# A change to a kernel

A Trainium2 kernel in raw Bass. Each change is traced through the code before it is run; then its result is given, and at the end why.

## The inputs

From the reference program:

~~~python
D_MODEL = 2048
BATCH = 1
SEQ = 256
DEPTH = 1
CHUNK = 64
EPS = 1e-6
S5_GROUPS = 32
S5_GROUP_DIM = 16
S5_WIDTH = S5_GROUPS * S5_GROUP_DIM
S5_STATE = 64
S5_DT_MIN = 1e-3
S5_DT_MAX = 1e-1
HG_HEADS = 6
HG_DK = 128
HG_DV = 128
HG_KEY_WIDTH = HG_HEADS * HG_DK
HG_WIDTH = HG_HEADS * HG_DV
ML_HEADS = 4
ML_DH = 192
ML_WIDTH = ML_HEADS * ML_DH
ML_CONV = 4
MIX_WIDTH = S5_WIDTH + HG_WIDTH + ML_WIDTH
N_BRANCH = 3
FFN_DIM = 5632
FFN_CONV = 3
IN_WIDTHS = (S5_WIDTH,
             HG_KEY_WIDTH, HG_KEY_WIDTH,
             HG_WIDTH, HG_WIDTH,
             ML_WIDTH, ML_WIDTH, ML_WIDTH,
             ML_HEADS, ML_HEADS,
             N_BRANCH * D_MODEL)
IN_TOTAL = 12040
_first_inputs = first_inputs
_narrow_inputs = first_inputs
MLA_HEADS = 8
Q_LORA = 512
KV_LORA = 512
QK_NOPE = 128
QK_ROPE = 64
V_DIM = 128
ROPE_THETA = 10000.0
Q_BLOCK = 128
DIL_HEADS = 8
DIL_DIM = 128
DIL_PATTERNS = ((128, 1), (512, 4), (2048, 16))
DIL_BLOCK = 64
N_BRANCH_2 = 2
def setup_inputs(seed=0):
    out = dict(first_inputs(seed))
    for name, value in second_inputs(seed + 1).items():
        if name != "x":
            out[name + "_2"] = value
    return out
def setup_inputs(seed=0):
    import zlib
    import numpy as np
    out = dict(_drawn_inputs(seed))
    spreads = {}
    factors = {'g_mix_2': 8.0,
     'b_gate_2': 8.0,
     'g_cq_2': 8.0,
     'w_uq_2': 8.0,
     'g_ckv_2': 8.0,
     'w_ukv_2': 6.286,
     'g_q_nope_2': 8.0,
     'g_q_rope_2': 8.0,
     'g_k_nope_2': 8.0,
     'g_k_rope_2': 8.0,
     'g_q_dil_2': 64.0,
     'g_k_dil_2': 64.0,
     'w_o_mla_2': 6.285,
     'g_ffn_2': 29.765}
    for name, (base, spread) in spreads.items():
        noise = np.random.default_rng([zlib.crc32(name.encode()), seed]).standard_normal(out[name].shape)
        drawn = base * np.exp(spread * noise) if base else spread * noise
        out[name] = __import__('jax').numpy.asarray(drawn.astype(out[name].dtype))
    for name, factor in factors.items():
        out[name] = (out[name] * factor).astype(out[name].dtype)
    return out
~~~

## The kernel

This version passes the check below. Parts that the changes do not touch are left out, as marked.

~~~python
from contextlib import ExitStack
import numpy as np
import concourse.bass as bass
from concourse import mybir
F32 = mybir.dt.float32
R32 = mybir.dt.float32r
I32 = mybir.dt.int32
ALU = mybir.AluOpType
ACT = mybir.ActivationFunctionType
AX = mybir.AxisListType
P = 128
T = 256
TB = T // P
D = 2048
KT = D // P
EPS = 1e-6
RING = 4
UNIT = KT * P
POOL_TURN = 2
AHEAD = 2
# ... lines 21 to 59 left out
class Count:
    def __init__(self, sem):
        self.sem, self.base, self.i, self.per, self.k = sem, 0, None, 0, 0
    def add(self, n=1):
        self.k += n
    def value(self):
        if self.i is None or self.per == 0:
            return self.base + self.k
        return self.i * self.per + (self.base + self.k)
    def enter(self, i, per):
        self.base, self.k, self.i, self.per = self.base + self.k, 0, i, per
    def leave(self, rounds):
        assert self.k == self.per, (self.k, self.per)
        self.base, self.k, self.i, self.per = self.base + self.per * rounds, 0, None, 0
class Units:
    def __init__(self, landed, rounded, lowered, consumed, drained):
        self.pos = 0
        self.landed, self.rounded, self.lowered, self.consumed, self.drained = (
            [Count(s) for s in sems] for sems in (landed, rounded, lowered, consumed, drained))
    def next(self, drained=True, split=False):
        s = self.pos % RING
        self.pos += 1
        self.landed[s].add(16)
        before, free = self.consumed[s].value(), self.drained[s].value()
        self.consumed[s].add()
        if split:
            self.rounded[s].add()
            self.lowered[s].add()
        if drained:
            self.drained[s].add()
        return s, self.landed[s].value(), before, self.consumed[s].value(), free
    def enter(self, i, turns=1, drained=1, split=0):
        self.turns = turns
        for counts, per in ((self.landed, 16), (self.rounded, split), (self.lowered, split),
                            (self.consumed, 1), (self.drained, drained)):
            for c in counts:
                c.enter(i, per * turns)
    def leave(self, n):
        self.pos += (n - 1) * self.turns * RING
        for c in self.landed + self.rounded + self.lowered + self.consumed + self.drained:
            c.leave(n)
# ... lines 101 to 106 stand in the diff
    with ExitStack() as ctx:
        def sb(name, shape, dt=F32):
            return ctx.enter_context(nc.sbuf_tensor(name, shape, dt))
        def alias(name, base, shape, at=0):
            return nc.alloc_sbuf_tensor_at(name, shape, R32, offset=base + at * T * 4)
        ring = sb("ring", [P, RING, UNIT])
        ring_base = nc.sbuf_base - RING * UNIT * 4
        xT = sb("xT", [P, KT, T])
        hT = sb("hT", [P, KT, T])
        hT_base = nc.sbuf_base - KT * T * 4
# ... lines 117 to 119 left out
        w_if = sb("w_if", [P, KT, 8])
        ones = sb("ones", [P, P])
        acol = sb("acol", [P, TB, ML])
# ... lines 123 to 132 left out
        def tiles(at, n):
            assert at + n * T <= ARENA, (at + n * T, ARENA)
            return arena[:, at:at + n * T].rearrange("p (k t) -> p k t", t=T)
        w_low = alias("w_low", ring_base, [P, RING, UNIT])
        w_high = alias("w_high", arena_base, [P, RING, UNIT], 94)
        h_low = alias("h_low", hT_base, [P, KT, T])
        mix_high, mix_low = (alias(f"mix_{n}", arena_base, [P, KT, T], a) for n, a in (("high", 46), ("low", 62)))
        in2_high, in2_low = (alias(f"in2_{n}", arena_base, [P, KT, T], a) for n, a in (("high", 34), ("low", 50)))
# ... lines 141 to 146 left out
        VN = arena[:, 34 * T:46 * T].rearrange("p (b h c) -> p b h c", b=TB, c=P)
# ... lines 148 to 154 left out
        HK, HPR, HX1 = tiles(W, 6), tiles(W + 6 * T, 6), tiles(W + 12 * T, 6)
        HX0, HF, HQ = MT[:, CX0:CX0 + 6], MT[:, F0:F0 + 6], MT[:, Q0:Q0 + 6]
        PD = tiles(W + 18 * T, 6)
# ... lines 158 to 160 left out
        SR = tiles(W, S5_STATES)
        SI = tiles(OG0 * T, S5_STATES)
        turn_c, turn_s = tiles(W + 16 * T, 4), tiles(W + 20 * T, 4)
        tmp_r, tmp_i = tiles(W + 24 * T, 4), tiles(W + 28 * T, 4)
        GA = tiles(W + 32 * T, 4)
        powers = arena[:, 90 * T:94 * T].rearrange("p (j n a) -> p j n a", j=4, a=S5_SIDE)
        ACTS = tiles(0, FF_TILES)
        cv = tiles(126 * T, 4)
        P2 = tiles(0, 26)
        VD = arena[:, 26 * T:34 * T].rearrange("p (b h c) -> p b h c", b=TB, c=P)
# ... lines 171 to 176 stand in the diff
        QD, KD = P2[:, 10:18], P2[:, 18:26]
        OA = P2[:, 0:8]
        ES = [SQ[:, 0:2], SQ[:, 2:4]]
        PS = [SQ[:, 4:6], SQ[:, 6:8]]
        BS = [MS[:, 0:2], MS[:, 2:4]]
        bank = [ctx.enter_context(nc.psum_tensor(f"bank{i}", [P, 2, T], F32)) for i in range(8)]
        bank_row = [b[:].rearrange("p a t -> p (a t)") for b in bank]
# ... lines 184 to 186 left out
        rounded = [sem(f"unit_rounded{s}") for s in range(RING)]
        lowered = [sem(f"unit_lowered{s}") for s in range(RING)]
        consumed = [sem(f"unit_consumed{s}") for s in range(RING)]
        drained = [sem(f"bank_drained{s}") for s in range(RING)]
# ... lines 191 to 196 left out
        norm_mean, norm_rooted, norm_done = sem("norm_mean"), sem("norm_rooted"), sem("norm_done")
# ... lines 198 to 219 left out
        merged_rounded, merged_lowered = sem("merged_rounded"), sem("merged_lowered")
# ... lines 221 to 229 left out
        def x_tiles():
            return [[(ones[:], hT[:, 4 * g + k]) for g in range(4) for k in range(2)]]
        def all_tiles(sq, n):
            return [[(ones[:], sq[:, k]) for k in range(n)]]
        def picked(h, part=0):
            return pick[:, part, HEADS - 1 - h:2 * HEADS - 1 - h]
        def each_tile(sq, n):
            return [[(picked(k), sq[:, k])] for k in range(n)]
# ... lines 238 to 240 left out
        NORMS = [
            dict(src=xT, sq=hT, ms=xms, rs=xrs, groups=x_tiles(), n=D),
            dict(src=HH, sq=MSQ, rows=ML, n=ML_DH, groups=[
                [(picked(h, 1 + a // 64 if b - a < P else 0), MSQ[:, k]) for k, a, b, _ in PIECES[h]]
                for h in range(ML)]),
            dict(src=HO, sq=HSQ, rows=HG, groups=each_tile(HSQ, HG), n=P),
# ... lines 247 to 254 stand in the diff
            dict(src=KD, sq=SQ, rows=HEADS, groups=each_tile(SQ, HEADS), n=P),
            dict(src=QN, sq=SQ, rows=HEADS, groups=each_tile(SQ, HEADS), n=P),
            dict(src=QR, sq=SQ[:, 0:4], ms=MS[:, 0:2], rs=RS[:, 0:2], n=64,
                 groups=[[(blk32, SQ[:, g]), (blk32, SQ[:, 2 + g])] for g in range(2)]),
            dict(src=KN, sq=SQ, rows=HEADS, groups=each_tile(SQ, HEADS), n=P),
            dict(src=xT, sq=hT, ms=xms, rs=xrs, groups=x_tiles(), n=D),
        ]
        @block.sync
        def _(sp):
            units = Units(landed, rounded, lowered, consumed, drained)
# ... lines 265 to 267 left out
            def load(src, cols=UNIT):
                s, _, before, _, _ = units.next(False)
                if not isinstance(before, int) or before > 0:
                    sp.wait_ge(consumed[s], before)
                sp.dma_start(ring[:, s, 0:cols], src).then_inc(landed[s], 16)
# ... lines 273 to 315 left out
            for b in range(2):
                sp.wait_ge(down_drained[b], 1 + 2 * KT // 2)
# ... lines 318 to 320 left out
        def _(pe):
            units = Units(landed, rounded, lowered, consumed, drained)
            down_free = [Count(s) for s in down_drained]
# ... lines 324 to 326 left out
            def mm(o, lhsT, rhs, first=True, last=True):
                return nc.tensor.matmul(o, lhsT, rhs, start=first, stop=last)
            def take():
                s, there, _, _, _ = units.next(False)
                pe.wait_ge(landed[s], there)
                return s
            def unit(body):
                s, there, _, _, free = units.next()
                pe.wait_ge(landed[s], there)
                if not isinstance(free, int) or free > 0:
                    pe.wait_ge(drained[s], free)
                body(s).then_inc(consumed[s], 1)
            def unit_split(body):
                s, _, _, _, free = units.next(split=True)
                pe.wait_ge(lowered[s], units.lowered[s].value())
                if not isinstance(free, int) or free > 0:
                    pe.wait_ge(drained[s], free)
                body(s).then_inc(consumed[s], 1)
            def rounds(n, body):
                with pe.Fori(0, n) as i:
                    units.enter(i)
                    for j in range(RING):
                        unit(body)
                units.leave(n)
# ... lines 351 to 361 left out
            def project_split(high, low, waits=None):
# ... lines 363 to 370 left out
            def after_norm(high, low):
# ... lines 372 to 380 left out
                    if k == 12:
                        pe.wait_ge(h_lowered_vector, 2 * n + 2)
                unit_split(project_split(high, low, waits))
            def project(s):
# ... lines 385 to 396 stand in the diff
            x_sums = [0]
            def sum_squares():
                n = NORMS[norm[0]]
                norm[0] += 1
                if n["src"] is xT:
                    x_sums[0] += 4
                    for k, (one, sq) in enumerate(n["groups"][0]):
                        if k % 2 == 0:
                            pe.wait_ge(x_paired, x_sums[0] - 3 + k // 2)
                        last = mm(bank[4][:, 0], one, sq, k == 0, k == 7)
# ... lines 407 to 409 left out
                if "rows" in n:
                    parts = [x for parts in n["groups"] for x in parts]
                    for k, (one, sq) in enumerate(parts):
                        last = mm(bank[4][0:HEADS, 0], one, sq, k == 0, k == len(parts) - 1)
# ... lines 414 to 427 left out
            def rows_back():
                pe.wait_ge(norm_done, norm[0])
            def banks_back():
                pe.wait_ge(norm_mean, norm[0])
            def down(acts_before):
                pe.wait_ge(acts_lowered, acts_before + SPLIT_UP)
                with pe.Fori(0, 8) as i:
# ... lines 435 to 437 left out
                    for b in range(2):
                        pe.wait_ge(down_drained[b], down_free[b].value())
                        down_free[b].add()
                        for q in range(4):
                            s, _, _, _, _ = units.next(False, split=True)
                            pe.wait_ge(lowered[s], units.lowered[s].value())
# ... lines 444 to 449 left out
                            last.then_inc(consumed[s], 1)
                units.leave(8)
                for c in down_free:
                    c.leave(8)
            pe.wait_ge(ones_set, 1)
            sum_squares()
# ... lines 456 to 462 stand in the diff
                for k in range(KT):
                    last = mm(bank[7][0:ML, g], w_if[:, k, g * ML:(g + 1) * ML], hT[:, k], k == 0, k == KT - 1)
            last.then_inc(if_summed, 1)
            pe.wait_ge(conv_act, 1)
            for part in range(2):
# ... lines 468 to 470 left out
                for h in range(ML):
                    for o, q0, q1, e in PIECES[h]:
                        for n, (k, _, _, _) in enumerate(PIECES[h]):
                            c = (2 * h + n) * ML_DH + e
                            last = mm(bank[4 + o // 2][q0:q1, o % 2], ring[:, s, c:c + q1 - q0], CA[:, k],
                                      n == 0, n == 1)
                last.then_inc(consumed[s], 1)
            rounds(1, project)
# ... lines 479 to 549 left out
            pe.wait_ge(norm_done, 3)
            for n in range(S5_STATES):
# ... lines 552 to 555 left out
                if n == S5_STATES - 1:
                    last.then_inc(consumed[sre], 1)
                last = mm(bank[4 + n % 4][:, 1], ring[:, sim_, c], MT[:, U0 + n // 4])
                last.then_inc(consumed[sim_] if n == S5_STATES - 1 else s5_fed, 1)
            rounds(6, project)
            cre, cim = take(), take()
            for f in range(S5_TILES):
                pe.wait_ge(s5_states, f + 1)
                for part, (slot, st) in enumerate(((cre, SR), (cim, SI))):
# ... lines 565 to 567 left out
                    if f == S5_TILES - 1:
                        last.then_inc(consumed[slot], 1)
# ... lines 570 to 575 left out
            last.then_inc(consumed[s], 1)
            Y = [MT[:, U0 + k] for k in range(4)] + [HQ[:, k] for k in range(6)] + [MT[:, O0 + k] for k in range(6)]
            def branches(s):
                for o, lo, hi in ((bank[s][:, 0], 0, 4), (bank[s][:, 1], 4, 10), (bank[4 + s][:, 0], 10, 16)):
                    for k in range(lo, hi):
                        last = mm(o, ring[:, s, k * P:(k + 1) * P], Y[k], k == lo, k == hi - 1)
                return last
            pe.wait_ge(s5_done, 1)
            rounds(4, branches)
            drained_all()
            pe.wait_ge(merged_lowered, KT)
# ... lines 587 to 591 left out
            rounds_split(21, project_split(up_high, h_low))
            down(0)
            sum_squares()
            banks_back()
            sum_squares()
# ... lines 597 to 604 stand in the diff
            def latent(src):
                def body(s):
                    for o in range(4):
                        for k in range(4):
                            c = (o * 4 + k) * P
                            last = mm(bank[s if o < 2 else 4 + s][:, o % 2], ring[:, s, c:c + P], src[:, k],
                                      k == 0, k == 3)
                    return last
                return body
            def latent_tokens(s):
                for b in range(TB):
                    for k in range(4):
# ... lines 617 to 625 stand in the diff
                unit(latent_tokens)
            drained_all()
            for j in range(6):
                sum_squares()
                unit(project)
# ... lines 631 to 637 left out
            pe.wait_ge(norm_done, 14)
            def scores(h):
                if h >= 2:
                    pe.wait_ge(at_exp, h - 1)
                for b in range(TB):
# ... lines 643 to 681 left out
            pe.wait_ge(merged_lowered, 2 * KT)
# ... lines 683 to 691 left out
        def _(act):
            units = Units(landed, rounded, lowered, consumed, drained)
# ... lines 694 to 696 left out
            def link(ins):
                ins.then_inc(act_chain, 1)
                chain.add()
                act.wait_ge(act_chain, chain.value())
            def drain(body):
                s, _, _, there, _ = units.next()
                act.wait_ge(consumed[s], there)
                body(s).then_inc(drained[s], 1)
            def rounds(n, body, split=0):
                with act.Fori(0, n) as i:
                    units.enter(i)
                    if split:
                        ahead.enter(i, drained=0, split=1)
                    for j in range(RING):
                        if split:
                            round_weights(UNIT)
                        drain(lambda s: body(s, i * RING + j))
                units.leave(n)
                if split:
                    ahead.leave(n)
            ahead = Units(landed, rounded, lowered, consumed, drained)
            def round_weights(cols):
                s, there, _, _, _ = ahead.next(False, split=True)
                act.wait_ge(landed[s], there)
                A(w_high[:, s, 0:cols], ring[:, s, 0:cols], ACT.Copy).then_inc(rounded[s], 1)
            def round_rounds(n, cols):
                with act.Fori(0, n) as i:
                    ahead.enter(i, drained=0, split=1)
                    for j in range(RING):
                        round_weights(cols)
                ahead.leave(n)
            splits = [0]
            def round_input(high):
                for g in range(4):
# ... lines 731 to 737 stand in the diff
                A(high[:, bass.ds(n, 1)], hT[:, bass.ds(n, 1)], ACT.Copy).then_inc(merged_rounded, 1)
            def merge(high):
                with act.Fori(0, 3) as i:
                    units.enter(i)
                    for j in range(RING):
                        round_merged(i * RING + j, high)
                units.leave(3)
                ahead.skip(units.pos + RING - ahead.pos, False)
                for j in range(RING):
                    if j >= RING - AHEAD:
                        round_weights(UNIT)
                    round_merged(3 * RING + j, high)
            def skip(n, turns=1, kept=True):
                units.skip(n * RING * turns, kept)
            def square():
                n = NORMS[norm[0]]
                norm[0] += 1
                if norm[0] > 1:
                    if norm[0] - 1 == 5:
                        act.wait_ge(norm_summed, 5)
                    else:
                        act.wait_ge(norm_done, norm[0] - 1)
                if n["src"] is xT:
                    for g in range(4):
# ... lines 762 to 766 left out
                        A(hT[:, c], xT[:, c], ACT.Square).then_inc(x_squared, 1)
                    return
                A(n["sq"], n["src"], ACT.Square).then_inc(norm_squared, 1)
            def root():
# ... lines 771 to 774 left out
                else:
                    m, r = ((n[k][:] if n[k] in (xms, xrs) else n[k]) for k in ("ms", "rs"))
                A(r, m, ACT.Sqrt).then_inc(norm_rooted, 1)
            def drained_all():
                for s, n in units.all_drained():
                    act.wait_ge(s, n)
            square()
            root()
            for j in range(AHEAD):
# ... lines 784 to 791 stand in the diff
            A(s5c[:, 0], vec[:, c:c + S5_STATES], ACT.Exp).then_inc(s5_fn, 1)
            act.wait_ge(s5_arg, 1)
            A(s5c[:, 7], s5c[:, 1], ACT.Exp)
            act.wait_ge(lb_arg, 1)
# ... lines 796 to 808 stand in the diff
                if j < AHEAD:
                    round_weights(UNIT)
                drain(lambda s: A(MT[:, Q0 + 2 * RING + j], bank[s][:, 0], ACT.Silu))
            def gates(at, n):
                def body(s, m):
                    if isinstance(m, int):
                        return A(G[:, at + m], bank[s][:, 0], ACT.Sigmoid)
                    return A(G[:, bass.ds(m + at, 1)], bank[s][:, 0:1], ACT.Sigmoid)
                rounds(n, body)
            def gate(n):
                drain(lambda s: A(G[:, n], bank[s][:, 0], ACT.Sigmoid))
# ... lines 820 to 824 left out
            for dst, scale in ((QH, 1.0), (KH, ML_DH ** -0.5)):
                s, _, _, there, _ = units.next(False)
                act.wait_ge(consumed[s], there)
# ... lines 828 to 866 left out
            _s, _, _, last_fed, _ = units.next(False)
            for n in range(S5_STATES):
                if n < S5_STATES - 1:
                    act.wait_ge(s5_fed, n + 1)
                else:
                    act.wait_ge(consumed[_s], last_fed)
                A(SR[:, n], bank[4 + n % 4][:, 0], ACT.Copy, scale=s5c[:, 11, n:n + 1])
                A(SI[:, n], bank[4 + n % 4][:, 1], ACT.Copy, scale=s5c[:, 11, n:n + 1]).then_inc(s5_scaled, 1)
# ... lines 875 to 881 left out
            s, _, _, there, _ = units.next(False)
            act.wait_ge(consumed[s], there)
# ... lines 884 to 894 left out
            def round_act(n):
                A(acts_high[:, bass.ds(n, 1)], ACTS[:, bass.ds(n, 1)], ACT.Copy).then_inc(acts_rounded, 1)
            def conv_round(i, cols, split):
                for j in range(2):
                    s, _, _, _, free = units.next()
# ... lines 900 to 905 left out
                    if split:
                        act.wait_ge(ff_done, acts.value())
                        round_act(i * 2 + j)
            def conv_rounds(first, n, split):
                with act.Fori(0, n) as i:
                    units.enter(i)
                    ahead.enter(i, drained=0, split=1)
# ... lines 913 to 917 left out
            def last_acts():
                A(acts_high[:, SPLIT_UP:], ACTS[:, SPLIT_UP:], ACT.Copy).then_inc(acts_rounded, 1)
            conv_rounds(0, SPLIT_UP // 2, True)
            conv_rounds(SPLIT_UP // 2, 21 - SPLIT_UP // 2, False)
            conv_round(21, [UNIT] * 2 + [DOWN * P] * 2, False)
# ... lines 923 to 925 left out
            for j in range(2):
                round_weights(DOWN * P)
            for j in range(AHEAD):
                round_weights(UNIT)
            skip(16, kept=False)
            for b in range(2):
                act.wait_ge(down_drained[b], 1 + KT // 2)
            square()
            root()
            square()
            root()
# ... lines 937 to 949 stand in the diff
                    A(a, bank[s][:], ACT.Copy)
                    return A(b, bank[4 + s][:], ACT.Copy)
                return body
            def tokens(j):
                def body(s):
                    A(VM[:, 0, 4 * j:4 * j + 4].rearrange("p h c -> p (h c)"), bank_row[s], ACT.Copy)
                    return A(VM[:, 1, 4 * j:4 * j + 4].rearrange("p h c -> p (h c)"), bank_row[4 + s], ACT.Copy)
                return body
            for dst, j in ((QN, 0), (QN, 1), (QR, 0), (KN, 0), (KN, 1)):
                drain(two_banks(dst[:, 4 * j:4 * j + 2], dst[:, 4 * j + 2:4 * j + 4]))
            for j in range(2):
                drain(tokens(j))
            drained_all()
            def gate2(n):
                drain(lambda s: A(G2[:, n], bank[s][:, 0], ACT.Sigmoid, bias=v("b_gate", n)))
# ... lines 965 to 973 left out
            for h in range(2 * HEADS):
                e, p = ES[h % 2], PS[h % 2]
                if h == HEADS:
                    for g in (0, 1):
                        A(BS[g], band[:, 0:2], ACT.Copy, scale=SLOPES[g]).then_inc(at_bias, 1)
# ... lines 979 to 989 left out
                if HEADS <= h < 2 * HEADS - 2:
                    A(BS[h % 2], band[:, 0:2], ACT.Copy, scale=SLOPES[h + 2 - HEADS]).then_inc(at_bias, 1)
# ... lines 992 to 997 left out
                A(p, bank[6][:], ACT.Copy).then_inc(at_pt, 1)
                act.wait_ge(at_out, h + 1)
                A((OA if h < HEADS else QD)[:, h % HEADS], bank[7][:, 0], ACT.Copy).then_inc(at_kept, 1)
# ... lines 1001 to 1007 left out
            def gate_round(i, cols, split):
                for j in range(2):
                    s, _, _, there, _ = units.next()
                    su, _, _, _, used = units.next()
                    round_weights(cols[2 * j])
                    act.wait_ge(consumed[s], there)
# ... lines 1014 to 1019 left out
            def gate_rounds(first, n, split):
                with act.Fori(0, n) as i:
                    units.enter(i)
                    ahead.enter(i, drained=0, split=1)
# ... lines 1024 to 1035 left out
        def _(dve):
            V = nc.vector
            units = Units(landed, rounded, lowered, consumed, drained)
# ... lines 1039 to 1041 left out
            def link(ins):
                ins.then_inc(dve_chain, 1)
                chain.add()
                dve.wait_ge(dve_chain, chain.value())
# ... lines 1046 to 1049 left out
            ahead = Units(landed, rounded, lowered, consumed, drained)
            def lower_weights(cols):
                s, _, _, _, _ = ahead.next(False, split=True)
                dve.wait_ge(rounded[s], ahead.rounded[s].value())
                tt(w_low[:, s, 0:cols], ring[:, s, 0:cols], w_high[:, s, 0:cols].bitcast(F32), SUB)\
                    .then_inc(lowered[s], 1)
            def lower_rounds(n, cols):
                with dve.Fori(0, n) as i:
                    ahead.enter(i, drained=0, split=1)
# ... lines 1059 to 1062 left out
            def normalise_split(gain, high, low):
                rs = reciprocal_root()
# ... lines 1065 to 1077 left out
                V.tensor_copy(xtmp[:, 0:1], rs[:, 0:1]).then_inc(norm_done, 1)
# ... lines 1079 to 1084 left out
            def reciprocal_root():
# ... lines 1086 to 1093 left out
                ms, rs = (n["ms"][:], n["rs"][:]) if one else (n["ms"], n["rs"])
# ... lines 1095 to 1109 left out
            def row_factors():
# ... lines 1111 to 1114 left out
                ms, rs, tmp = xms[0:n["rows"]], xrs[0:n["rows"]], xtmp[0:n["rows"]]
                V.tensor_scalar(ms, bank[4][0:n["rows"], 0], 1.0 / n["n"], EPS, M, ADD).then_inc(norm_mean, 1)
# ... lines 1117 to 1121 left out
                tt(rs, rs, tmp).then_inc(norm_rows, 1)
# ... lines 1123 to 1125 left out
            def final_norm():
                rs = reciprocal_root()
# ... lines 1128 to 1134 left out
                V.tensor_copy(xtmp[:, 0:1], rs[:, 0:1]).then_inc(norm_done, 1)
# ... lines 1136 to 1138 left out
            def skip(n, kept=True):
                units.skip(n * RING, kept)
# ... lines 1141 to 1163 left out
            reduced(r2, kc, float(np.pi / 2)).then_inc(s5_arg, 1)
# ... lines 1165 to 1216 left out
            link(tt(cr, cr, den))
            link(tt(ci, zi, lr))
            link(tt(t1, am1, li))
            link(tt(ci, ci, t1, SUB))
            link(tt(ci, ci, den))
# ... lines 1222 to 1228 stand in the diff
                link(V.tensor_scalar(o, x, w[3], w[4], M, ADD))
                for j in range(1, 4):
                    last = stt(o[:, j:], x[:, 0:T - j], w[3 - j], o[:, j:], M, ADD)
                    if k < ML_TILES - 1 or j < 3:
# ... lines 1233 to 1239 stand in the diff
            stt(rows[:, 0], rows[:, 3], -1.0, rows[:, 3], M, MAX).then_inc(rows_abs, 1)
            link(V.tensor_scalar(rows[:, 3], rows[:, 3], 0.0, None, MIN))
            dve.wait_ge(rows_log, 1)
            link(tt(rows[:, 3], rows[:, 3], rows[:, 0], SUB))
            link(V.memset(rows[:, 4], 1.0))
# ... lines 1245 to 1248 left out
            units.skip(2, False)
            skip(1)
# ... lines 1251 to 1286 left out
            tt(MT[:, O0:O0 + 6], HH, MT[:, O0:O0 + 6]).then_inc(norm_done, 1)
            dve.wait_ge(norm_done, 2)
# ... lines 1289 to 1311 left out
            for lvl in range(9):
                dve.wait_ge(hg_scored, lvl + 1)
                if lvl == 8:
                    V.tensor_copy(PO[:, 0:4].rearrange("p h c -> p (h c)"), bank_row[4])
                    V.tensor_copy(PO[:, 4:6].rearrange("p h c -> p (h c)"), bank_row[5][:, 0:2 * P]).then_inc(hg_taken, 1)
# ... lines 1317 to 1330 left out
            tt(HQ, HO, MT[:, OG0:OG0 + 6]).then_inc(norm_done, 1)
            dve.wait_ge(norm_done, 3)
# ... lines 1333 to 1376 left out
            s, _, _, there, _ = units.next(False)
            dve.wait_ge(consumed[s], there)
# ... lines 1379 to 1385 left out
            def rounds_split(n, body):
                with dve.Fori(0, n) as i:
                    units.enter(i)
                    ahead.enter(i, drained=0, split=1)
                    for j in range(RING):
                        s, _, _, there, _ = units.next()
                        lower_weights(UNIT)
                        dve.wait_ge(consumed[s], there)
# ... lines 1394 to 1403 left out
            def gated(parts):
                def body(i):
                    for j in range(RING):
                        s, _, _, there, _ = units.next()
                        if i is None and j >= RING - AHEAD:
                            lower_weights(UNIT)
                        dve.wait_ge(consumed[s], there)
# ... lines 1411 to 1427 left out
            def down(after):
                def turn(i, cols):
                    for b in range(2):
                        for q in range(4):
                            s, _, _, there, _ = units.next(False)
                            if cols[4 * b + q]:
                                lower_weights(cols[4 * b + q])
                        dve.wait_ge(consumed[s], there)
# ... lines 1436 to 1438 left out
                with dve.Fori(0, 7) as i:
                    units.enter(i, turns=2, drained=0)
                    ahead.enter(i, turns=2, drained=0, split=1)
# ... lines 1442 to 1455 left out
            def conv_pairs(i, cols):
                for j in range(2):
                    for half in range(2):
                        s, _, _, there, free = units.next()
# ... lines 1460 to 1463 left out
                        dve.wait_ge(consumed[s], there)
# ... lines 1465 to 1473 left out
                    dve.wait_ge(silu_pair, pairs.value())
                    tt(ACTS[:, bass.ds(i * 2 + j, 1)], cv[:, 2 * j:2 * j + 1], cv[:, 2 * j + 1:2 * j + 2])\
                        .then_inc(ff_done, 1)
            with dve.Fori(0, 21) as i:
                units.enter(i)
                ahead.enter(i, drained=0, split=1)
                chain.enter(i, 8)
                pairs.enter(i, 2)
                conv_pairs(i, [UNIT] * RING)
            units.leave(21)
            ahead.leave(21)
            chain.leave(21)
            pairs.leave(21)
            conv_pairs(21, [UNIT] * 2 + [DOWN * P] * 2)
            down(UNIT)
            for b in range(2):
                dve.wait_ge(down_drained[b], 1 + KT // 2)
            final_norm()
# ... lines 1492 to 1506 stand in the diff
            def rope(x1, x2, n):
                c, s = cos.broadcast_to([P, n, T]), sin.broadcast_to([P, n, T])
                a, b, c2 = MS[:, 0:n], MS[:, 2:2 + n], MS[:, 4:4 + n]
                link(tt(a, x1, c))
# ... lines 1511 to 1514 left out
                tt(x2, c2, b, ADD).then_inc(norm_done, 1)
            def heads(x, gain):
# ... lines 1517 to 1519 left out
                last.then_inc(norm_done, 1)
            rs = reciprocal_root()
# ... lines 1522 to 1530 left out
            rs = reciprocal_root()
# ... lines 1532 to 1539 left out
            dve.wait_ge(norm_done, 14)
# ... lines 1541 to 1568 left out
            def gate_pairs(i, cols):
                for j in range(2):
                    lower_weights(cols[2 * j])
                    lower_weights(cols[2 * j + 1])
                    sg, _, _, _, gate_free = units.next()
                    s, _, _, there, _ = units.next()
                    dve.wait_ge(consumed[s], there)
                    dve.wait_ge(drained[sg], gate_free + 1)
                    tt(ACTS[:, bass.ds(i * 2 + j, 1)], cv[:, 2 * j:2 * j + 1], bank[s][:, 0:1]).then_inc(drained[s], 1)
            with dve.Fori(0, 21) as i:
                units.enter(i)
                ahead.enter(i, drained=0, split=1)
# ... lines 1581 to 1586 left out
        def _(pool):
            ahead = Units(landed, rounded, lowered, consumed, drained)
            splits, merged, acts = [0], Count(merged_rounded), Count(acts_rounded)
            def lower(low, whole, high):
                return nc.gpsimd.tensor_tensor(low, whole, high.bitcast(F32), ALU.subtract)
            def lower_input(high, low):
                for g in range(2):
                    c = slice(4 * g, 4 * g + 4)
                    pool.wait_ge(h_rounded, 4 * splits[0] + g + 1)
                    lower(low[:, c], hT[:, c], high[:, c]).then_inc(h_lowered_pool, 1)
                splits[0] += 1
            def lower_merged(high):
                with pool.Fori(0, KT) as i:
                    merged.enter(i, 1)
                    merged.add()
                    pool.wait_ge(merged_rounded, merged.value())
                    c = bass.ds(i, 1)
                    lower(h_low[:, c], hT[:, c], high[:, c]).then_inc(merged_lowered, 1)
                merged.leave(KT)
            def lower_round(i, cols, split):
                for j in range(2):
                    if 2 * j == POOL_TURN:
                        ahead.skip(POOL_TURN, False, split=True)
                        s, _, _, _, _ = ahead.next(False, split=True)
                        pool.wait_ge(rounded[s], ahead.rounded[s].value())
                        lower(w_low[:, s, 0:cols], ring[:, s, 0:cols], w_high[:, s, 0:cols]).then_inc(lowered[s], 1)
                        ahead.skip(RING - 1 - POOL_TURN, False, split=True)
                    if split:
                        acts.add()
                        pool.wait_ge(acts_rounded, acts.value())
                        c = bass.ds(i * 2 + j, 1)
                        lower(acts_low[:, c], ACTS[:, c], acts_high[:, c]).then_inc(acts_lowered, 1)
            def lower_conv_ffn():
                for n, split in ((SPLIT_UP // 2, True), (21 - SPLIT_UP // 2, False)):
                    with pool.Fori(0, n) as i:
                        ahead.enter(i, drained=0, split=1)
                        acts.enter(i, 2 * split)
                        lower_round(i, UNIT, split)
                    ahead.leave(n)
# ... lines 1626 to 1628 left out
                pool.wait_ge(acts_rounded, acts.value())
                lower(acts_low[:, SPLIT_UP:], ACTS[:, SPLIT_UP:], acts_high[:, SPLIT_UP:]).then_inc(acts_lowered, 1)
            def lower_acts():
                with pool.Fori(0, SPLIT_UP) as i:
                    acts.enter(i, 1)
                    acts.add()
                    pool.wait_ge(acts_rounded, acts.value())
                    c = bass.ds(i, 1)
                    lower(acts_low[:, c], ACTS[:, c], acts_high[:, c]).then_inc(acts_lowered, 1)
                acts.leave(SPLIT_UP)
# ... lines 1639 to 1651 stand in the diff
_OUT = (P, KT, T)
def kernel(**inputs):
    import concourse.bacc as _bacc
    from concourse.bass_utils import run_bass_kernel_spmd as _run
    arrays = host_layout({k: np.asarray(a) for k, a in inputs.items()})
    nc = _bacc.Bacc("TRN2", target_bir_lowering=False, num_devices=1)
    t = {k: nc.dram_tensor("in_" + k, a.shape, mybir.dt.from_np(a.dtype), kind="ExternalInput").ap()
         for k, a in arrays.items()}
    out = nc.dram_tensor("out", _OUT, F32, kind="ExternalOutput").ap()
    build(nc, t, out)
    r = _run(nc, [{"in_" + k: a for k, a in arrays.items()}], core_ids=[0])
    y = np.asarray(r.results[0]["out"])
    return np.ascontiguousarray(y.transpose(2, 1, 0)).reshape(1, T, D)
def unit_tiles(w, group=1):
# ... lines 1666 to 1671 stand in the diff
def columns(x):
    return x.reshape(-1, P).T
def host_layout(g):
    a = {}
    w = g["w_in"][0]
# ... lines 1677 to 1682 stand in the diff
    for h in range(ML):
        for n, (_, lo, hi, e) in enumerate(PIECES[h]):
            for part in range(2):
                qk[part, lo:hi, h, n] = g["ml_w_qk"][0][h, e:e + hi - lo, part * ML_DH:(part + 1) * ML_DH]
    a["w_qk"] = qk.reshape(2, P, 8 * ML_DH)
    s5b = np.zeros((2, P, S5_STATES, P), np.float32)
    s5c = np.zeros((2, P, S5_STATES, P), np.float32)
# ... lines 1690 to 1696 left out
    a["s5_b"], a["s5_c"] = s5b.reshape(2, P, UNIT), s5c.reshape(2, P, UNIT)
    a["w_glu"] = unit_tiles(g["s5_w_glu"][0], 4)
    a["w_branch"] = unit_tiles(g["w_branch"][0])
    a["w_out"] = unit_tiles(g["w_out"][0])
    swap = np.stack([np.arange(FF_TILES), FF_TILES + np.arange(FF_TILES)], axis=1).ravel()
    a["w_up"] = unit_tiles(g["ffn_w_up"][0])[swap]
    a["w_down"] = down_tiles(g["ffn_w_down"][0])
# ... lines 1704 to 1709 stand in the diff
    ukv = g["w_ukv_2"][0].reshape(512, HEADS, 256)
    vals = ukv[:, :, 128:].reshape(4, P, 2, 512).transpose(2, 1, 0, 3).reshape(2, P, UNIT)
    a["w_ukv"] = np.concatenate([unit_tiles(ukv[:, :, 0:128].reshape(512, -1), 4), vals], axis=0)
    a["w_mix2"] = unit_tiles(np.concatenate([g["w_o_mla_2"][0], g["w_o_dil_2"][0]], axis=0))
    a["w_o2"] = unit_tiles(g["w_o_2"][0])
    a["w_up2"] = unit_tiles(g["w_gate_up_2"][0])[swap]
    a["w_down2"] = down_tiles(g["w_down_2"][0])
    vec = np.zeros((P, VCOLS), np.float32)
    def put(name, cols, rows=P):
        vec[0:rows, VAT[name]:VAT[name] + cols.shape[1]] = cols
# ... lines 1720 to 1778 left out
~~~

## The check

Each version is built for the chip and then run in the instruction-level simulator with its race detector on. The run must end, and the outputs must be finite and agree with the reference within bounds. A version can fail by a data race, a semaphore race, a deadlock, NaN or inf, wrong values, a read of memory that it has not written, or a refusal by the build. The simulator fills memory that was never written with NaN and refuses most reads of bytes that still belong to an earlier tile.

## Change 1, to the kernel above

~~~diff
--- before.py
+++ after.py
@@ -101,6 +101,14 @@
     def skip(self, n, drained=True, split=False):
         for _ in range(n):
             self.next(drained, split)
+    def token_flags(self, odd):
+        return [(q < 2) == odd for q in range(RING)]
+    def token_banks(self, odd):
+        return [(self.pos + q) % RING for q, kept in enumerate(self.token_flags(odd)) if kept]
+    def skip_tokens(self, groups):
+        for g in range(groups):
+            for kept in self.token_flags(g % 2 == 1):
+                self.next(kept, True)
     def all_drained(self):
         return [(c.sem, c.value()) for c in self.drained]
 def build(nc, t, out):
@@ -171,6 +179,7 @@
         G2 = tiles(34 * T, 32)
         QN, QR, KN = tiles(66 * T, 8), tiles(74 * T, 4), tiles(78 * T, 8)
         VM = arena[:, 86 * T:94 * T].rearrange("p (b h c) -> p b h c", b=TB, c=P)
+        LSQ, LMS, LRS = tiles(78 * T, 4), tiles(82 * T, 1), tiles(83 * T, 1)
         SQ, MS, RS = tiles(94 * T, 8), tiles(102 * T, 8), tiles(110 * T, 8)
         band = tiles(118 * T, 6)
         CQ, CKV, KR = P2[:, 0:4], P2[:, 4:8], P2[:, 8:10]
@@ -247,8 +256,8 @@
             dict(src=xT, sq=hT, ms=xms, rs=xrs, groups=x_tiles(), n=D),
             dict(src=xT, sq=hT, ms=xms, rs=xrs, groups=x_tiles(), n=D),
             dict(src=xT, sq=hT, ms=xms, rs=xrs, groups=x_tiles(), n=D),
-            dict(src=CQ, sq=SQ[:, 0:4], ms=MS[:, 0:1], rs=RS[:, 0:1], groups=all_tiles(SQ, 4), n=512),
-            dict(src=CKV, sq=SQ[:, 0:4], ms=MS[:, 0:1], rs=RS[:, 0:1], groups=all_tiles(SQ, 4), n=512),
+            dict(src=CQ, sq=LSQ, ms=LMS, rs=LRS, groups=all_tiles(LSQ, 4), n=512),
+            dict(src=CKV, sq=LSQ, ms=LMS, rs=LRS, groups=all_tiles(LSQ, 4), n=512),
             dict(src=KR, sq=SQ[:, 0:2], ms=MS[:, 0:1], rs=RS[:, 0:1], n=64,
                  groups=[[(blk32, SQ[:, 0]), (blk32, SQ[:, 1])]]),
             dict(src=QD, sq=SQ, rows=HEADS, groups=each_tile(SQ, HEADS), n=P),
@@ -385,12 +394,21 @@
                 for k in range(KT):
                     last = mm(bank[s][:, 0], ring[:, s, k * P:(k + 1) * P], hT[:, k], k == 0, k == KT - 1)
                 return last
-            def project_tokens(s):
-                for b in range(TB):
-                    for k in range(KT):
-                        last = mm(bank[s][:, b, 0:P], hT[:, k, b * P:(b + 1) * P], ring[:, s, k * P:(k + 1) * P],
-                                  k == 0, k == KT - 1)
-                return last
+            def tokens(odd, high, low):
+                banks = units.token_banks(odd)
+                for s in banks:
+                    pe.wait_ge(drained[s], units.drained[s].value())
+                for q, kept in enumerate(units.token_flags(odd)):
+                    s, _, _, _, _ = units.next(kept, True)
+                    pe.wait_ge(lowered[s], units.lowered[s].value())
+                    for b in range(TB):
+                        o, tok = bank_row[banks[b]], slice(b * P, (b + 1) * P)
+                        for j in range(4):
+                            k, c = 4 * q + j, slice(512 * j, 512 * (j + 1))
+                            mm(o, high[:, k, tok], w_high[:, s, c], k == 0, False)
+                            mm(o, high[:, k, tok], w_low[:, s, c], False, False)
+                            last = mm(o, low[:, k, tok], w_high[:, s, c], False, k == KT - 1)
+                    last.then_inc(consumed[s], 1)
             def drained_all():
                 for s, n in units.all_drained():
                     pe.wait_ge(s, n)
@@ -456,7 +474,8 @@
             after_norm(mix_high, mix_low)
             for j in range(9):
                 unit_split(project_split(mix_high, mix_low))
-            rounds(3, project_tokens)
+            for g in range(3):
+                tokens(g % 2 == 1, mix_high, mix_low)
             rounds_split(6, project_split(mix_high, mix_low))
             pe.wait_ge(cst_landed, 48)
             for g in range(2):
@@ -597,8 +616,9 @@
             after_norm(in2_high, in2_low)
             unit_split(project_split(in2_high, in2_low))
             rounds_split(6, project_split(in2_high, in2_low))
-            rounds(2, project_tokens)
+            tokens(False, in2_high, in2_low)
             sum_squares()
+            tokens(True, in2_high, in2_low)
             banks_back()
             sum_squares()
             banks_back()
@@ -617,9 +637,10 @@
                         last = mm(bank_row[s + 4 * b], CKV[:, k, b * P:(b + 1) * P],
                                   ring[:, s, k * 512:(k + 1) * 512], k == 0, k == 3)
                 return last
-            pe.wait_ge(norm_done, 8)
+            pe.wait_ge(norm_done, 7)
             for j in range(3):
                 unit(latent(CQ))
+            pe.wait_ge(norm_done, 8)
             for j in range(2):
                 unit(latent(CKV))
             for j in range(2):
@@ -731,7 +752,16 @@
                     act.wait_ge(h_scaled, 4 * splits[0] + g + 1)
                     A(high[:, 4 * g:4 * g + 4], hT[:, 4 * g:4 * g + 4], ACT.Copy).then_inc(h_rounded, 1)
                 splits[0] += 1
-            merged = Count(merged_rounded)
+            def tokens(dst, g, split):
+                banks = units.token_banks(g % 2 == 1)
+                for kept in units.token_flags(g % 2 == 1):
+                    s, _, _, there, _ = units.next(kept, True)
+                    if split:
+                        round_weights(UNIT)
+                act.wait_ge(consumed[s], there)
+                for b in range(TB):
+                    A(dst[:, b, 4 * g:4 * g + 4].rearrange("p h c -> p (h c)"), bank_row[banks[b]],
+                      ACT.Copy).then_inc(drained[banks[b]], 1)
             def round_merged(n, high):
                 s, _, _, _, free = units.next()
                 act.wait_ge(drained[s], free + 1)
@@ -784,8 +814,7 @@
                 round_weights(UNIT)
             round_input(mix_high)
             for j in range(10):
-                if j < 10 - AHEAD:
-                    round_weights(UNIT)
+                round_weights(UNIT)
                 drain(lambda s: A(MT[:, U0 + j], bank[s][:, 0], ACT.Copy))
             act.wait_ge(vec_landed, 16)
             c = VAT["log_dt"]
@@ -796,13 +825,8 @@
             A(lb[:, 1], lb[:, 0], ACT.Exp).then_inc(lb_exp, 1)
             A(s5c[:, 8], s5c[:, 4], ACT.Sin)
             A(s5c[:, 9], s5c[:, 6], ACT.Sin).then_inc(s5_fn, 1)
-            rounds(2, lambda s, n: A(VN[:, :, bass.ds(n, 1)].rearrange("p a b c -> p a (b c)"),
-                                     bank[s][:, :, 0:P], ACT.Copy))
-            ahead.skip(12, False)
-            for j in range(RING):
-                if j >= RING - AHEAD:
-                    round_weights(UNIT)
-                drain(lambda s: A(VN[:, :, 2 * RING + j], bank[s][:, :, 0:P], ACT.Copy))
+            for g in range(3):
+                tokens(VN, g, True)
             rounds(3, lambda s, n: A(MT[:, bass.ds(n + F0, 1)], bank[s][:, 0:1], ACT.Sigmoid), split=1)
             rounds(2, lambda s, n: A(MT[:, bass.ds(n + Q0, 1)], bank[s][:, 0:1], ACT.Silu), split=1)
             for j in range(RING):
@@ -937,13 +961,16 @@
             round_input(in2_high)
             rounds(6, lambda s, n: A(P2[:, bass.ds(n, 1)], bank[s][:, 0:1], ACT.Copy), split=1)
             for j in (24, 25):
+                round_weights(UNIT)
                 drain(lambda s: A(P2[:, j], bank[s][:, 0], ACT.Copy))
-            rounds(2, lambda s, n: A(VD[:, :, bass.ds(n, 1)].rearrange("p a b c -> p a (b c)"),
-                                     bank[s][:, :, 0:P], ACT.Copy))
             drained_all()
             square()
+            tokens(VD, 0, True)
             root()
+            for j in range(2):
+                round_weights(UNIT)
             square()
+            tokens(VD, 1, False)
             root()
             def two_banks(a, b):
                 def body(s):
@@ -1222,7 +1249,7 @@
             link(V.tensor_scalar(nci, ci, -1.0, None, M))
             units.skip(10)
             drained_all()
-            ahead.skip(12, False)
+            ahead.skip(12, False, split=True)
             for k in range(ML_TILES):
                 x, o = MT[:, CX0 + k], CA[:, k]
                 w = [v("ml_conv", 5 * k + j) for j in range(5)]
@@ -1233,7 +1260,8 @@
                         link(last)
             last.then_inc(conv_ready, 1)
             lower_rounds(6, UNIT)
-            skip(9)
+            units.skip_tokens(3)
+            skip(6)
             dve.wait_ge(if_summed, 1)
             link(V.tensor_scalar(rows[:, 2], bank[7][0:ML, 0], v("b_ig", 0, ML), None, ADD))
             link(V.tensor_scalar(rows[:, 3], bank[7][0:ML, 1], v("b_fg", 0, ML), None, ADD))
@@ -1492,15 +1520,16 @@
             dve.wait_ge(norm_done, 5)
             normalise_split("g_mix", in2_high, in2_low)
             lower_rounds(6, UNIT)
+            ahead.skip(8, False, split=True)
             skip(6)
             units.skip(2)
-            skip(2)
             drained_all()
             for src, gain in ((CQ, "g_cq"), (CKV, "g_ckv")):
                 rs = reciprocal_root()
                 for k in range(4):
                     last = stt(src[:, k], src[:, k], v(gain, k), rs[:, 0])
                 last.then_inc(norm_done, 1)
+            units.skip_tokens(2)
             units.skip(7)
             drained_all()
             cos, sin = band[:, 4:5], band[:, 5:6]
@@ -1639,13 +1668,23 @@
                 acts.add()
                 pool.wait_ge(acts_rounded, acts.value())
                 lower(acts_low[:, SPLIT_UP:], ACTS[:, SPLIT_UP:], acts_high[:, SPLIT_UP:]).then_inc(acts_lowered, 1)
+            def lower_weights():
+                s, _, _, _, _ = ahead.next(False, split=True)
+                pool.wait_ge(rounded[s], ahead.rounded[s].value())
+                lower(w_low[:, s], ring[:, s], w_high[:, s]).then_inc(lowered[s], 1)
             lower_input(mix_high, mix_low)
+            ahead.skip(10, False, split=True)
+            for j in range(12):
+                lower_weights()
             lower_merged(out_high)
             lower_input(up_high, h_low)
-            for n, split in ((10, True), (12, False), (24, True), (2 + 24 + 2 + 24 + 3 + 16, False), (16 + AHEAD, True)):
+            for n, split in ((24, True), (2 + 24 + 2 + 24 + 3 + 16, False), (16 + AHEAD, True)):
                 ahead.skip(n, False, split)
             lower_conv_ffn()
             lower_input(in2_high, in2_low)
+            ahead.skip(62 + 26, False, split=True)
+            for j in range(8):
+                lower_weights()
             lower_merged(out2_high)
             lower_input(up_high, h_low)
             lower_acts()
@@ -1666,6 +1705,9 @@
     K, N = w.shape
     a = w.reshape(K // P, P, N // P, P).transpose(2, 1, 0, 3).reshape(N // P // group, group, P, K)
     return np.ascontiguousarray(a.transpose(0, 2, 1, 3)).reshape(N // P // group, P, group * K)
+def token_units(w):
+    n = w.shape[1] // 512
+    return np.ascontiguousarray(w.reshape(4, 4, P, n, 512).transpose(3, 0, 2, 1, 4)).reshape(4 * n, P, UNIT)
 def down_tiles(w):
     a = w.reshape(4, DOWN, P, KT, P).transpose(3, 0, 2, 1, 4)
     return np.ascontiguousarray(a).reshape(4 * KT, P, DOWN * P)
@@ -1677,6 +1719,7 @@
     at = np.cumsum([0, 512, 768, 768, 768, 768, 768, 768, 768, 4, 4])
     cut = [w[:, at[n]:at[n + 1]] for n in range(10)]
     a["w_mix"] = unit_tiles(np.concatenate([cut[n] for n in (0, 5, 3, 6, 2, 7, 1, 4)], axis=1))
+    a["w_mix"][10:22] = token_units(np.concatenate([cut[3], cut[6]], axis=1))
     a["w_gates"] = unit_tiles(w[:, at[10]:])
     a["w_if"] = np.ascontiguousarray(w[:, at[8]:at[10]].reshape(KT, P, 8).transpose(1, 0, 2))
     qk = np.zeros((2, P, ML, 2, ML_DH), np.float32)
@@ -1704,6 +1747,7 @@
     w = g["w_in_2"][0]
     x1, x2 = w[:, 1024:1056], w[:, 1056:1088]
     a["w_in2"] = unit_tiles(np.concatenate([w[:, 0:1024], x1, x1, x1, x1, x2, x2, x2, x2, w[:, 1088:]], axis=1))
+    a["w_in2"][26:34] = token_units(w[:, 3136:4160])
     uq = g["w_uq_2"][0].reshape(512, HEADS, 192)
     a["w_uq"] = unit_tiles(np.concatenate([uq[:, :, 0:128].reshape(512, -1), uq[:, :, 128:160].reshape(512, -1),
                                            uq[:, :, 160:192].reshape(512, -1)], axis=1), 4)
~~~

### Trace

1. Hunks in order.
- `Units`: `token_flags`, `token_banks`, `skip_tokens`; only two of four units count in `drained`.
- Buffers: `LSQ`, `LMS`, `LRS` at arena tiles 78..84. The CQ and CKV norms move to them from `SQ`, `MS`, `RS`.
- PE: `project_tokens` becomes `tokens(odd, high, low)`, with `w_high`, `w_low` and whole 512-column banks. It runs three groups in stage one and two in stage two, around `sum_squares()`. The latent wait splits into `norm_done` 7 and 8.
- ACT: `tokens(dst, g, split)`, extra `round_weights`, `merged` removed.
- DVE: skips become split-counted or `skip_tokens`.
- Pool: `lower_weights` for 12 and 8 units, with matching skips.
- Host: `token_units` fills `w_mix[10:22]` and `w_in2[26:34]`.

2. Host layout. `token_units` turns w into (n, 4, P, 4, 512): unit 4n+q, partition p, column 512j+c holds w[(4q+j)*128+p, 512n+c]. PE takes `k, c = 4 * q + j, slice(512 * j, ...)`, which agrees. cut[3] and cut[6] give 1536 columns, so 12 units, after 4+6=10 tiles. For `w_in2`, tile 26 starts at column 3328 of the concatenation; 3328-1280+1088=3136, and 1024 columns give 8 units. Both targets come from a fresh concatenated array and are writable. This closes.

3. Banks in stage one. The position is 10. Group 0 (`odd` False) keeps q=2,3: slots 12%4=0 and 1. Group 1 keeps q=0,1: units 14,15, slots 2,3. Group 2 keeps units 20,21, slots 0,1. PE and ACT both compute `banks` before their four `next` calls, so they agree. DVE's `skip_tokens(3)` uses g%2 likewise, and 12 + `skip(6)` = 36 units equals the old `skip(9)`.

4. Is a bank overwritten before its drain? PE waits `pe.wait_ge(drained[s], units.drained[s].value())`. Group 0 waits for units 8 and 9, group 1 for 6 and 7, group 2 for group 0's copies. `rounds_split(6, ...)` starts at unit 22, slot 2, whose `free` includes group 1's increment. ACT reads banks 0,1 while PE writes 2,3, so no bank is shared at once.

5. Accumulation. `k == 0` starts each bank once, at q=0,j=0 on the high product, and the stop falls on k=15's last product. The two interleaved groups are in different banks. The Trainium skill's PSUM page says the starting clear covers only the one bank, so neither group disturbs the other. The operands are 128 stationary columns and 512 moving columns, one full bank: legal sizes.

6. `consumed[s]` is raised by the last matmul of each q. ACT waits only for the fourth unit, then copies both banks. The TensorE page states matmuls complete in program order, so the earlier products have landed. Each copy raises its own bank's `drained`.

7. Split chain in stage one. ACT rounds 2 units ahead, then 10 in the loop, which is units 0..11. `tokens` rounds 12..15, 16..19, 20..23. Units stand at 22 and `ahead` at 24, the lead of two that `rounds(3, ..., split=1)` needs; the removed code left the same lead. Pool: skip 10, lower 10..21. DVE: `ahead.skip(12, False, split=True)`, then lowers 22..45. Every slot has one lowerer per unit.

8. Does `w_high` get overwritten early? `w_low` is an alias of the ring, so Pool subtracts in place, with the operand form of the existing Pool `lower`. Rounding unit n waits for landed n; the load waits for `consumed` of n-4, which follows all products of n-4. Pool waits for `rounded`. Pool's and DVE's increments of one `lowered[s]` are ordered by the same chain (18 consumed, 22 loaded, rounded, lowered).

9. Deadlock in stage one? At group 0, rounding 15 needs consumed 11; PE needs drains of 8 and 9 (issued before) and lowered 10, 11 (rounded at j=8,9). The consumed wait for 13 needs rounded 13, done. Group 1: rounding 19 needs consumed 15, which needs drains of units 6,7. Group 2: rounding 23 needs consumed 19, which needs group 0's drains. All precede.

10. Pool's later positions. Formerly 10+12+24+71+18=135; now 22 + 24+71+18 = 135. The printed skips put w_out's start at 117 and the convolution FFN's at 133, with a lead of two. 22 turns bring it to 223, and the down units end at 285, so 62 remain; +26 lands on unit 311, the first VD unit. This assumes the hidden lines hold the 22nd turn, as ACT and DVE print theirs.

11. Stage two banks. 311%4=3. Even group: units 313,314, banks 1,2. Odd group: units 315,316, banks 3,0. `sum_squares()` uses bank 4, so no clash. The latent units start at 319 with slots 3,0,1, using banks 3/7, 0/4, 1/5. Bank 4 is guarded by the `banks_back()` after the second sum.

12. Stage two ACT order. Two units are rounded ahead, 24 in rounds, 2 at j=24,25 (26,27 relative), 4 in `tokens(VD, 0, True)`, 2 after `root()`: 34 in all. For 28..31, consumed 24..27 is needed, and PE can run 26,27 once Pool lowers them. `root()` needs PE's `sum_squares()`, which stands right after group 0. The second `square()` waits for `norm_done` 7, which needs only DVE; DVE's `drained_all()` now covers just the 26 projections. PE's second group waits for rounding 32,33, which ACT does before that square. No cycle.

13. Overlap. `w_high` is 94..126 and thus covers `SQ`, `MS`, `RS` and most of `band`. `LSQ..LRS` at 78..84 lie clear of `in2_low` (50..66), and of `QN` and `QR` (66..78). They do overlap `KN` (78..86). KN's copies wait for `latent(CKV)` to be consumed, which waits for `norm_done` 8, set after DVE's last read of `LRS`. QN and QR may be written after `norm_done` 7 and do not touch it. CKV's square into `LSQ` waits for `norm_done` 7, after PE's first sum. KR's square into `SQ` comes after ACT's wait for consumed unit 33, the last `w_high` read. This closes.

14. `band` (118..124) lies in `w_high` slot 3, now written and read by units 311 and 315, later than before. Its load and what gates it are in left-out SP lines. After seven more unit loads it would be ordered (unit 325's load waits for unit 321); directly after the 34 `w_in2` loads it would not be. Those lines do not show. DVE's alignment of `ahead` before the next merge is also unseen; ACT's printed form, `units.pos + RING - ahead.pos`, absorbs the extra 8.

15. The removed ACT `merged` has no printed use; `round_merged` increments `merged_rounded` directly. VN (34..46) stays below `mix_high` at 46, and VD (26..34) below `in2_high` at 34.

16. No fault follows from the printed lines. The riskiest new access is `w_high` over `SQ`, `MS`, `RS` during the latent norms, closed by `LSQ, LMS, LRS` at 78 and the wait for `norm_done` 8 before KN. The remaining risk is an unseen `band` load, which would be a data race. A pass is forecast.

Verdict before the run: it passes the check (chance of passing: 75 in 100).

### Result

The version passed the check.

## Why change 1 passed

A near version read memory that it had not written, or went out of bounds:

~~~text
RuntimeError: Attempt to read data for sbuf tensor w_high_50 (id: 24) accessed memory that's potentially conflicting with
  - arena (line 117, 
~~~

From that version to this one:

~~~diff
--- before.py
+++ after.py
@@ -1521,4 +1521,5 @@
             normalise_split("g_mix", in2_high, in2_low)
             lower_rounds(6, UNIT)
+            ahead.skip(8, False, split=True)
             skip(6)
             units.skip(2)
~~~

The easiest place to break is DVE's bookkeeping for units that ACT rounds and Pool lowers. In stage two these are the 8 VD units. ACT raises `rounded` for each, which is 2 per slot of the four-slot ring. DVE lowers none of them, yet its next `lower_weights` waits with `dve.wait_ge(rounded[s], ahead.rounded[s].value())`. `ahead.skip(8, False, split=True)` adds those 2 per slot to DVE's own counts.

The near version differs only by lacking that line. The skip in `merge`, `ahead.skip(units.pos + RING - ahead.pos, False)`, realigns the position, so the slots still match, but each later wait value is 2 too low. It can be met before ACT has rounded the unit, and DVE then reads `w_high` early. Those bytes had meanwhile been used under `arena` names, since `w_high` lies at tiles 94 to 126 over `SQ`, `MS`, `RS` and `band`. The message says this: a read of `w_high_50` conflicting with `arena`. It does not name the instruction; likely it is a DVE lowering of the later merge or feed-forward weights.

The rule comes from the code: each engine keeps its own `Count`, and a wait means the right event only if every increment by others is counted.

On a chip. No chip run of this version is shown, and a pass in the simulator leaves that open.

The trace in hindsight. Steps 7 to 13 support the pass, but none traced the stage-two DVE skip that the near version shows to be decisive. Step 7 checked only its stage-one counterpart.

Step 14 is true of ACT in "absorbs the extra 8", since ACT rounds those units itself and its `round_weights` waits on `landed`. It gives no assurance for DVE: a skip of the form `ahead.skip(units.pos + RING - ahead.pos, False)` leaves `split` False, so it moves the position and adds nothing to `rounded`, where DVE needs 2 per slot. Step 13 is false in "most of `band`": tiles 118 to 124 lie wholly inside 94 to 126.

Step 10 rested on a left-out 22nd turn, and step 14 on left-out `band` loads. The pass settles both doubts for the simulator only.

To carry over. When another engine takes over units of a shared ring, check that every engine with its own counters advances both its position and, for the units it skips, each semaphore count that it later waits on; a skip that realigns the position, or one that is a multiple of the ring length, hides the error in the slot.
